# A change to a kernel

A Trainium2 kernel in Tile. Each change is traced through the code before it is run; then its result is given, and at the end why.

## The inputs

From the reference program:

~~~python
D_MODEL = 1024
BATCH = 1
SEQ = 256
DEPTH = 1
DEC_BATCH = 1
DEC_SEQ = 2048
PAST_LEN = 128
GRID_W = 64
WIN_ROWS = 8
WIN_COLS = 16
NA_HEADS = 8
NA_HEAD_DIM = D_MODEL // 16
NA_WIDTH = NA_HEADS * NA_HEAD_DIM
F_GROUPS = 8
F_GROUP_DIM = D_MODEL // 16
F_WIDTH = F_GROUPS * F_GROUP_DIM
MIX_WIDTH = NA_WIDTH + F_WIDTH
IN_WIDTH = 4 * NA_WIDTH + 2 * F_WIDTH
Q_BLOCK_COLS = 16
N_COL_BLOCKS = GRID_W // Q_BLOCK_COLS
K_SLAB_COLS = 2 * Q_BLOCK_COLS
RMS_EPS = 1e-6
NEG_INF = -1e30
kernel_name = 'hybrid_na_fourier_encoder'
_drawn_inputs = setup_inputs
def setup_inputs(seed: int = 0) -> dict:
    key = jax.random.key(seed)
    ks = jax.random.split(key, 12)
    f32 = jnp.float32
    nrm = lambda k, shp: jax.random.normal(k, shp, f32)
    return {
        'x_prompt': nrm(ks[0], (BATCH, SEQ, D_MODEL)),
        'x_sample': nrm(ks[1], (DEC_BATCH, DEC_SEQ, D_MODEL)),
        'w_in': nrm(ks[2], (DEPTH, D_MODEL, IN_WIDTH)) * D_MODEL ** -0.5,
        'rpb': nrm(ks[3], (DEPTH, NA_HEADS, 2 * WIN_ROWS - 1, 2 * WIN_COLS - 1)) * 0.5,
        'w_fourier': nrm(ks[4], (DEPTH, F_WIDTH, F_WIDTH)) * F_WIDTH ** -0.5,
        'b_fourier': nrm(ks[5], (DEPTH, F_WIDTH)) * 0.01,
        'g_pre': 1.0 + 0.1 * nrm(ks[6], (DEPTH, D_MODEL)),
        'g_na': 1.0 + 0.1 * nrm(ks[7], (DEPTH, NA_WIDTH)),
        'g_f': 1.0 + 0.1 * nrm(ks[8], (DEPTH, F_WIDTH)),
        'w_out': nrm(ks[9], (DEPTH, MIX_WIDTH, D_MODEL)) * MIX_WIDTH ** -0.5,
        'g_post': 1.0 + 0.1 * nrm(ks[10], (DEPTH, D_MODEL)),
    }
def setup_inputs(seed=0):
    import zlib
    import numpy as np
    out = dict(_drawn_inputs(seed))
    spreads = {}
    factors = {'b_fourier': 7.811}
    for name, (base, spread) in spreads.items():
        noise = np.random.default_rng([zlib.crc32(name.encode()), seed]).standard_normal(out[name].shape)
        drawn = base * np.exp(spread * noise) if base else spread * noise
        out[name] = __import__('jax').numpy.asarray(drawn.astype(out[name].dtype))
    for name, factor in factors.items():
        out[name] = (out[name] * factor).astype(out[name].dtype)
    return out
~~~

## The kernel

This version passes the check below. Parts that the changes do not touch are left out, as marked.

~~~python
from collections import deque
from contextlib import ExitStack
import numpy as np
import concourse.bacc as bacc
import concourse.bass as bass
import concourse.tile as tile
from concourse import mybir
from concourse.bass_utils import run_bass_kernel_spmd
F32 = mybir.dt.float32
F32R = mybir.dt.float32r
I32 = mybir.dt.int32
AF = mybir.ActivationFunctionType
ALU = mybir.AluOpType
PSUM = bass.MemoryType.PSUM
DRAM = bass.MemoryType.DRAM
TP, TS = 256, 2048
T = TP + TS
D = 1024
KC = 8
NA = 512
EPS = 1e-6
BIG = 1e30
NCOL = 1154
NG = 13
ORDER = [0, 1, 8, 2, 3, 4, 5, 6, 7]
LAG = 2
FS = 3
YS = 0
FN = 5
YB = 3
FR = 8
FR0 = 7
AS = 8
XP = range(3, 14, 2)
AR = 24
WS0 = 1
PB = 2
WB = 2
EB = 3
MEND = 59
SQ = 288
MJ = 0
SJ = 1
LASTN = 3
TD = 6
MAN = {mybir.EngineType.Activation, mybir.EngineType.DVE, mybir.EngineType.Pool, mybir.EngineType.SP}
def constants():
    c = {}
    c["ident"] = np.eye(128, dtype=np.float32)
    n1 = np.arange(128)
    f1 = np.zeros((128, 128))
# ... lines 52 to 145 left out
def pbc(ap, n=128):
    return bass.AP(tensor=ap.tensor, offset=ap.offset, ap=[[0, n]] + [list(d) for d in ap.ap[1:]])
def newton(nc, y, s, t):
    if y.shape[-1] == 1:
        nc.vector.scalar_tensor_tensor(out=t, in0=y, scalar=s, in1=y, op0=ALU.mult, op1=ALU.mult)
    else:
        nc.vector.tensor_tensor(out=t, in0=y, in1=y, op=ALU.mult)
        nc.vector.tensor_tensor(out=t, in0=t, in1=s, op=ALU.mult)
    nc.vector.tensor_scalar(t, t, -0.5, 1.5, ALU.mult, ALU.add)
def rsqrt_act(nc, pool, dst, ssum, n, scale):
    s = pool.tile([128, n], F32, tag="rs", name="rs")
    nc.vector.tensor_scalar(s, ssum, scale, EPS, ALU.mult, ALU.add)
    y = pool.tile([128, n], F32, tag="ry", name="ry")
    nc.scalar.activation(y, s, AF.Sqrt)
    nc.vector.reciprocal(y, y)
    t = pool.tile([128, n], F32, tag="rt", name="rt")
    newton(nc, y, s, t)
    nc.vector.tensor_tensor(out=dst, in0=y, in1=t, op=ALU.mult)
def mm3(nc, out, lh, ll, rh, rl, first, last):
    nc.tensor.matmul(out, lh, rh, start=first, stop=False)
    nc.tensor.matmul(out, lh, rl, start=False, stop=False)
    nc.tensor.matmul(out, ll, rh, start=False, stop=last)
def build(tc, A, O):
    nc = tc.nc
    es = ExitStack()
    es.enter_context(tc.manual_schedule(engines={mybir.EngineType.PE}))
    cst = es.enter_context(tc.tile_pool(name="cst", bufs=1))
    dr = es.enter_context(tc.tile_pool(name="dr", bufs=1, space=DRAM))
    qD = dr.tile([4, 128, T], F32, name="qD")
    kD = dr.tile([4, 128, T], F32, name="kD")
    vD = dr.tile([2, 36, 32, 512], F32, name="vD")
    zD = dr.tile([2, 512, T], F32, name="zD")
    ZD = dr.tile([128, 16, 512], F32, name="ZD")
    uD = dr.tile([TP, 512], F32, name="uD")
    invD = dr.tile([1, T], F32, name="invD")
    sD = dr.tile([1, T], F32, name="sD")
    oD = dr.tile([T, D], F32, name="oD")
    yD = dr.tile([2, 4, 128, T], F32, name="yD")
    woD = dr.tile([2, 2, 4, 128, D], F32, name="woD")
    ident = cst.tile([128, 128], F32, name="ident")
    ones = cst.tile([128, 1], F32, name="ones")
    nc.vector.memset(ones, 1.0)
    gpre = cst.tile([128, KC], F32, name="gpre")
    gpq = cst.tile([128, KC], F32, name="gpq")
    gmix = cst.tile([128, KC], F32, name="gmix")
    bfs = cst.tile([128, 4], F32, name="bfs")
    invt = cst.tile([128, 18], F32, name="invt")
    invu = cst.tile([128, 16], F32, name="invu")
    invf = cst.tile([128, 18], F32, name="invf")
    inva = cst.tile([128, 18], F32, name="inva")
    dnyq = cst.tile([128, 2], F32, name="dnyq")
    cm = cst.tile([128, 2, 40], F32, name="cm")
    rmask = cst.tile([128, 11], F32, name="rmask")
    pf = ExitStack()
    gp = pf.enter_context(tc.tile_pool(name="gp", bufs=NG))
    ph = ExitStack()
    hp = ph.enter_context(tc.tile_pool(name="hp", bufs=1))
    st = ph.enter_context(tc.tile_pool(name="st", bufs=2))
    ps = es.enter_context(tc.tile_pool(name="ps", bufs=3, space=PSUM))
    mmc = [0]
    def mmt(n):
        x = mmc[0] % 5 > 2
        mmc[0] += 1
        return ps.tile([128, n], F32, tag="t" if x else "a", name="mm", bufs=2 if x else 3)
    hH = hp.tile([128, KC, T], F32R, name="hH")
    hL = hp.tile([128, KC, T], F32R, name="hL")
    raw = hp.tile([128, 2, 2, 512], F32, tag="ib", name="raw")
    def gt(shape, dtype, name):
        return gp.tile(shape, dtype, tag="g", name=name)
    def load(shape, src, name):
        t = gt(shape, F32, name)
        nc.sync.dma_start(t, src)
        return t
    def split(raw, shape, g, eng):
        eng.tensor_tensor(out=raw, in0=raw, in1=g.unsqueeze(2).to_broadcast(shape), op=ALU.mult)
        wh = gt(shape, F32R, "wh")
        nc.scalar.copy(wh, raw)
        wl = gt(shape, F32R, "wl")
        nc.vector.tensor_tensor(out=wl, in0=raw, in1=wh.bitcast(F32), op=ALU.subtract)
        return wh, wl
    US = [128, 2, 512]
    def load_w(name, kp):
        nc.sync.dma_start(raw[:, kp % 2], A[name][kp])
    def w_tiles():
        return gt(US, F32R, "wh"), gt(US, F32R, "wl")
    def fold_u(kp):
        t = gt(US, F32, "uc")
        gj = raw[:, kp % 2].rearrange("p k (g j) -> p k g j", j=64)
        hgs = t.rearrange("p k (h g s) -> p k h g s", h=2, s=32)
        for k in range(2):
            nc.scalar.copy(hgs[:, k, :, :, 0], gj[:, k, :, ::32].rearrange("p g h -> p h g"))
        for h, op in ((0, ALU.add), (1, ALU.subtract)):
            nc.gpsimd.tensor_tensor(out=hgs[:, :, h, :, 1:], in0=gj[:, :, :, 1:32], in1=gj[:, :, :, 63:32:-1], op=op)
        return t
    def split_w(w, kp, ks=range(2), src=None):
        wh, wl = w
        for k in ks:
            g = gpre[:, 2 * kp + k:2 * kp + k + 1]
            r = (raw[:, kp % 2] if src is None else src)[:, k]
            nc.scalar.activation(wh[:, k], r, AF.Copy, scale=g)
            nc.vector.scalar_tensor_tensor(out=wl[:, k], in0=r, scalar=g, in1=wh[:, k].bitcast(F32),
                                           op0=ALU.mult, op1=ALU.subtract)
    def xload(c):
        return load([128, KC, 128], A["xt"][c], "xr")
    man = ExitStack()
    man.enter_context(tc.manual_schedule(engines=MAN))
    warm = cst.tile([128, 1], F32, name="warm")
    nc.scalar.activation(warm, ones, AF.Sqrt)
# ... lines 254 to 262 left out
    def x_split(c, ks=slice(0, 8)):
        xr = xs[c][:, ks]
        ts = slice(c * 128, c * 128 + 128)
        h, l = hH[:, ks, ts], hL[:, ks, ts]
        nc.scalar.copy(h, xr)
        (nc.gpsimd if c in XP else nc.vector).tensor_tensor(out=l, in0=xr, in1=h.bitcast(F32), op=ALU.subtract)
    def x_square(c):
        xr = xs[c]
        nc.scalar.activation(xr, xr, AF.Square)
        sq = st.tile([128, 128], F32, tag="sq", name="sq", bufs=4)
        nc.vector.tensor_reduce(out=sq, in_=xr.rearrange("p k t -> p t k"), axis=mybir.AxisListType.X, op=ALU.add)
        return sq
    def v_mm(c, kps):
        if c not in vps:
            vps[c] = ps.tile([128, 512], F32, tag="b", name="pv", bufs=2) if c % 7 > 4 else mmt(512)
        ts = slice(c * 128, c * 128 + 128)
        for kp in kps:
            for k in range(2):
                kk = 2 * kp + k
                mm3(nc, vps[c], hH[:, kk, ts], hL[:, kk, ts], wv[kp][0][:, k], wv[kp][1][:, k],
                    kk == 0, kk == KC - 1)
    def v_out(c):
        o = st.tile([128, 512], F32, tag="f", name="vo", bufs=3)
        nc.scalar.activation(o, vps.pop(c), AF.Copy, scale=invt[:, c:c + 1])
        nc.sync.dma_start(vD[c % 2, c // 2 * 4:c // 2 * 4 + 4].rearrange("r c e -> (r c) e"), o)
    def stats(c):
        p = ps.tile([128, 2], F32, tag="c", name="pst", bufs=1)
        for j in range(2):
            nc.tensor.matmul(p[:, j:j + 1], sqs_.pop(c + j), ones, start=True, stop=True)
        rsqrt_act(nc, st, invt[:, c:c + 2], p, 2, 1.0 / D)
    f1 = st.tile([128, 128], F32, name="f1", bufs=1)
    f1h = st.tile([128, 128], F32R, name="f1h", bufs=1)
    f1l = st.tile([128, 128], F32R, name="f1l", bufs=1)
# ... lines 296 to 301 left out
    load_w("wv", 2)
    xs.append(xload(2))
    split_w(wv[1], 1)
    x_split(1)
    load_w("wv", 3)
    xs.append(xload(3))
    split_w(wv[2], 2)
    x_split(2)
# ... lines 310 to 313 left out
    for c in range(18):
# ... lines 315 to 318 left out
        if c + 4 < 18:
            xs.append(xload(c + 4))
        if c > 2:
            v_mm(c, range(4))
        if c % 2 == 1:
            stats(c - 1)
        if c % 2 == 0 and c > 1:
            v_out(c - 2)
            v_out(c - 1)
        if c == 5:
            for t, n in ((ident, "ident"), (gmix, "gmix"), (bfs, "bf"), (dnyq, "dnyq"), (rmask, "rmask"), (f1, "f1")):
                nc.sync.dma_start(t, A[n])
            nc.sync.dma_start(cm, A["cmask"].rearrange("p (b x) -> p b x", b=2))
# ... lines 332 to 334 left out
            nc.vector.tensor_tensor(out=f1l, in0=f1, in1=f1h.bitcast(F32), op=ALU.subtract)
        if c in (11, 12):
            load_w("wu", c - 11)
        if c in (14, 16):
            uc.append(fold_u(c // 2 - 7))
            load_w("wu", c // 2 - 5)
        if c in (15, 17):
            uw.append(w_tiles())
            split_w(uw[-1], c // 2 - 7, src=uc[-1])
        if c == 17:
            nc.sync.dma_start(invD.rearrange("o (t p) -> p (o t)", p=128), invt)
            nc.sync.dma_start(invu, invD[0:1, TP:].rearrange("o (p n) -> p (o n)", n=16))
    v_out(16)
    v_out(17)
    man.close()
    pend = []
    def u_stage1(n2, uh, ul):
        pz = ps.tile([128, 512], F32, tag="b", name="pz", bufs=2)
        mm3(nc, pz, f1h, f1l, uh, ul, True, True)
        z = st.tile([128, 512], F32, tag="f", name="z", bufs=3)
        nc.vector.tensor_copy(z, pz)
        nc.sync.dma_start(ZD[:, n2, :], z)
    def u_mm(g, p, ks):
        cols = slice(g * 128, g * 128 + 128) if g < 2 else slice(TP + g - 2, T, 16)
        for k in ks:
            wh, wl = uw[k // 2]
            mm3(nc, p, hH[:, k, cols], hL[:, k, cols], wh[:, k % 2, :], wl[:, k % 2, :], k == 0, k == KC - 1)
    def u_out(g, p):
        if pend:
            u_stage1(*pend.pop())
        if g < 2:
            o = st.tile([128, 512], F32, tag="f", name="uo", bufs=3)
            nc.scalar.activation(o, p, AF.Copy, scale=invt[:, g:g + 1])
            nc.sync.dma_start(uD[g * 128:g * 128 + 128, :], o)
            return
        n2 = g - 2
        uh = st.tile([128, 512], F32R, tag="fh", name="uh", bufs=2)
        nc.scalar.activation(uh, p, AF.Copy, scale=invu[:, n2:n2 + 1])
        ul = st.tile([128, 512], F32R, tag="ul", name="ul", bufs=1)
        nc.vector.scalar_tensor_tensor(out=ul, in0=p, scalar=invu[:, n2:n2 + 1], in1=uh.bitcast(F32),
                                       op0=ALU.mult, op1=ALU.subtract)
        pend.append((n2, uh, ul))
    BS = [128, KC, 128]
    uw += [w_tiles() for x in range(2)]
    for gs in (range(4), *((g,) for g in range(4, 14)), range(14, 18)):
        ps_ = [mmt(512) for g in gs]
        for g, p in zip(gs, ps_):
            u_mm(g, p, range(4))
        if gs[0] == 0:
            for x in (2, 3):
                split_w(uw[x], x, src=fold_u(x))
            inv_bc = hp.tile([128, T], F32, tag="ib", name="inv_bc")
            nc.sync.dma_start(inv_bc, pbc(invD[0:1, :]))
        if gs[0] == 14:
            nraw = load(BS, A["wz"][0], "wr")
            nw = split(nraw, BS, gpre, nc.gpsimd)
        for g, p in zip(gs, ps_):
            u_mm(g, p, range(4, 8))
            u_out(g, p)
    CH = [slice(0, 256)] + [slice(TP + 512 * i, TP + 512 * i + 512) for i in range(4)]
    for b in range(16):
# ... lines 396 to 400 left out
        if b % 2 == 0:
            wraw = load([128, D], A["wo"][hf, c], "wr")
        else:
            g = gmix[:, hf * 4 + c:hf * 4 + c + 1]
            oh = gt([128, D], F32R, "wh")
            nc.scalar.activation(oh, wraw, AF.Copy, scale=g)
            ol = gt([128, D], F32R, "wl")
            nc.vector.scalar_tensor_tensor(out=ol, in0=wraw, scalar=g, in1=oh.bitcast(F32), op0=ALU.mult,
                                           op1=ALU.subtract)
            nc.sync.dma_start(woD[hf, 0, c], oh.bitcast(F32))
            nc.sync.dma_start(woD[hf, 1, c], ol.bitcast(F32))
        rows = slice(blk * 128, blk * 128 + 128)
        for cs in CH:
# ... lines 414 to 419 left out
            f = st.tile([128, 512], F32, tag="f", name="f", bufs=3)
# ... lines 421 to 426 left out
            else:
                for i in range(2):
                    half = lambda a: a.rearrange("p (a b r c) -> p a b r c", b=2, r=4, c=32)[:, :, i]
                    nc.vector.tensor_tensor(
                        out=f[:, :n].rearrange("p (a r b c) -> p a r b c", r=4, b=2, c=32)[:, :, :, i],
                        in0=half(p[:, :n]), in1=half(inv_bc[:, cs]), op=ALU.mult)
            if kind < 2:
                nc.scalar.activation(f[:, :n], f[:, :n], AF.Silu)
# ... lines 435 to 437 left out
    def load_z(gq):
        r = []
        for j in range(2):
            z = gt([128, 2, 512], F32, "zg")
            for i in range(2):
                g8 = (gq * 4 + 2 * j + i) * 8
                nc.sync.dma_start(z[:, i, :], ZD[g8:g8 + 8].rearrange("o n c -> (o n) c"))
            r += [z[:, 0, :], z[:, 1, :]]
        return r
    def load_d(j):
        return load([128, 8, 128], A["d2"][:, 8 * j:8 * j + 8, :], "d2")
# ... lines 449 to 453 left out
    kp = es.enter_context(tc.tile_pool(name="kp", bufs=2, side="right"))
    tp = es.enter_context(tc.tile_pool(name="tp", bufs=1, side="right"))
    jl = es.enter_context(tc.tile_pool(name="jl", bufs=3, side="right"))
    pq_ = ExitStack()
    sqp = pq_.enter_context(tc.tile_pool(name="sqp", bufs=1, side="right"))
    sqs = sqp.tile([128, T], F32, name="sqs")
    ab = pf.enter_context(tc.tile_pool(name="ab", bufs=1))
    ptb = [ps.tile([128, 512], F32, tag="t", name="ptb", bufs=2) for i in range(2)]
# ... lines 462 to 464 left out
    sm = pg.enter_context(tc.tile_pool(name="smF", bufs=1))
    f256 = sm.tile([128, 2, 258], F32, name="f256")
    nc.sync.dma_start(f256, A["f256"])
    up = sm.tile([128, 2, 512], F32, name="up")
    nc.sync.dma_start(up, uD.rearrange("(t p) c -> p t c", p=128))
    cs2 = sm.tile([128, 2, 64], F32, name="cs2")
    nc.sync.dma_start(cs2, A["cs"])
    c32 = sm.tile([128, 4, 96], F32, name="c32")
    nc.sync.dma_start(c32, A["c32"])
    wf = sm.tile([128, 4, 512], F32, name="wf")
    nc.sync.dma_start(wf, A["wf"])
    AB = []
    for m in range(2):
        AB.append([ab.tile([128, 2, NCOL], F32R, name=f"ab{x}{m}") for x in "hl"])
    a32 = ab.tile([96, NCOL], F32R, name="a32")
    AC = [[x[:, c % 2] for x in AB[c // 2]] for c in range(4)]
    def split_ps(dh, dl, src):
        nc.scalar.copy(dh, src)
        nc.vector.tensor_tensor(out=dl, in0=src, in1=dh.bitcast(F32), op=ALU.subtract)
    def dft(p, c, pairs):
        sts = [(p[32 * r:32 * r + 32], slice(256, 512, 8)) for r in range(3)] if c == 4 else \
            [(p, slice(c * 128, c * 128 + 128))]
        for out, cols in sts:
            for x, (z, d) in enumerate(pairs):
                nc.tensor.matmul(out, z[:, cols], d, start=x == 0, stop=x == len(pairs) - 1)
    def split_ab(c, view, p):
        if c < 4:
            split_ps(view(AC[c][0]), view(AC[c][1]), p)
        else:
            nc.scalar.copy(view(a32), p)
            lo = view(a32[64:96])
            nc.vector.tensor_tensor(out=lo, in0=p[64:96], in1=lo.bitcast(F32), op=ALU.subtract)
    def stage2(gq, zg, c):
# ... lines 498 to 500 left out
        p = ps.tile([np_, 4, 64], F32, tag="c" if x else "b", name="pab", bufs=1 if x else 2)
# ... lines 502 to 505 left out
        if gq == 0:
            p = ps.tile([np_, 1], F32, tag="a", name="pny")
            dft(p, c, [(zg[0], dnyq[:, m:m + 1])])
            split_ab(c, lambda a: a[:, 1024:1025], p)
        if gq == 2:
            p = ps.tile([np_, 129], F32, tag="a", name="pup")
            dft(p, c, [(up[:, t], f256[:, t, 129 * m:129 * m + 129]) for t in range(2)])
            split_ab(c, lambda a: a[:, 1025:1154], p)
    PQ = []
    w32 = ab.tile([96, 512], F32R, name="w32")
    def pq(m):
        h = gt([128, 2, 512], F32R, "pqh")
        l = gt([128, 2, 512], F32R, "pql")
        for c in range(2):
            p = ps.tile([128, 512], F32, tag="a", name="ppq")
            for x in range(2):
                nc.tensor.matmul(p[64 * x:64 * x + 64], cs2[:, m, :], wf[:, 2 * c + x, :], start=True, stop=True)
            split_ps(h[:, c], l[:, c], p)
        PQ.append((h, l))
    def pq32():
        p = ps.tile([96, 512], F32, tag="a", name="ppq")
        for c in range(4):
            nc.tensor.matmul(p, c32[:, c], wf[:, c], start=c == 0, stop=c == 3)
        nc.scalar.copy(w32, p)
        nc.vector.tensor_tensor(out=w32[32:64], in0=p[32:64], in1=w32[32:64].bitcast(F32), op=ALU.subtract)
# ... lines 531 to 540 left out
    KQ = T // 4
    def load_k(pr):
        kh = kp.tile([128, T], F32R, tag="kh", name="kh")
        kl = kp.tile([128, T], F32R, tag="kl", name="kl")
        return kh, kl
    def fetch_k(kk, pr, x):
        ts = slice(x * (T // 2), (x + 1) * (T // 2))
        nc.sync.dma_start(kk[1][:, ts].bitcast(F32), kD[pr, :, ts])
    def split_k(kk, x):
        ts = slice(x * KQ, (x + 1) * KQ)
        nc.scalar.copy(kk[0][:, ts], kk[1][:, ts].bitcast(F32))
        nc.gpsimd.tensor_tensor(out=kk[1][:, ts], in0=kk[1][:, ts].bitcast(F32), in1=kk[0][:, ts].bitcast(F32),
                                op=ALU.subtract)
    def load_t(pr):
        tt = tp.tile([128, 2, 2, 480], F32, tag="tt", name="tt")
        return tt, [(tt, A["tt"][pr])]
    def mask_t(tt, b, h):
        v = tt[:, b, h].rearrange("p (i x) -> p i x", x=40)
        nc.gpsimd.tensor_tensor(out=v, in0=cm[:, b].unsqueeze(1).to_broadcast([128, 12, 40]), in1=v,
                                op=ALU.subtract)
    def mask_i(ti, tt, b, h):
        nc.gpsimd.tensor_tensor(out=ti[:, b, h].rearrange("p (i x) -> p i x", x=40),
                                in0=tt[:, b, h, :440].rearrange("p (i x) -> p i x", x=40),
                                in1=rmask.unsqueeze(2).to_broadcast([128, 11, 40]), op=ALU.add)
    vmain = {}
    def get_v(pr, key):
        if (pr, key) not in vmain:
            t = jl.tile([128, 2, 128], F32, tag="vm", name="vm", bufs=6)
            blk = key % 9
            nc.sync.dma_start(t, vD[:, 4 * blk:4 * blk + 4, :, pr * 128:pr * 128 + 128]
                              .rearrange("b r c e -> (r c) b e"))
            vmain[pr, key] = t
        return vmain[pr, key]
    def units_of(pr):
        units = []
        for rb in ORDER:
# ... lines 577 to 586 left out
            for b in range(2):
                units.append((g, b))
        return units
    def prep(g):
        rb, pr = g["rb"], g["pr"]
        cs = slice(pr * 128, pr * 128 + 128)
        ts = slice(rb * 256, rb * 256 + 256)
        qh = jl.tile([128, 256], F32R, tag="qh", name="qh", bufs=3)
        ql = jl.tile([128, 256], F32R, tag="ql", name="ql", bufs=3)
        nc.sync.dma_start(ql.bitcast(F32), qD[pr, :, ts])
        g["qh"], g["ql"] = qh, ql
        g["v"] = [get_v(pr, x) for x in g["blks"]]
        ve = jl.tile([88, 2, 128], F32, tag="ve", name="ve", bufs=3)
        for b in range(2):
            c0 = 0 if b == 0 else 24
            nc.sync.dma_start(ve[:8 * g["nr"], b, :], vD[1 - b, g["k0"]:g["k0"] + g["nr"], c0:c0 + 8, cs])
        g["ve"] = ve
        za = jl.tile([128, 256], F32, tag="za", name="za", bufs=3)
        nc.sync.dma_start(za, zD[1, cs, ts])
        g["za"] = za
    def split_q(g):
        qh, ql = g["qh"], g["ql"]
        nc.scalar.copy(qh, ql.bitcast(F32))
        nc.gpsimd.tensor_tensor(out=ql, in0=ql.bitcast(F32), in1=qh.bitcast(F32), op=ALU.subtract)
    U = [units_of(pr) for pr in range(4)]
# ... lines 612 to 617 left out
    tin = tp.tile([128, 2, 2, 440], F32, tag="ti", name="ti")
    for d, x in jobs:
        nc.sync.dma_start(d, x)
    for b in range(2):
        for h in range(2):
            mask_t(ttn, b, h)
            mask_i(tin, ttn, b, h)
    prep(U[0][0][0])
    prep(U[0][2][0])
    split_q(U[0][0][0])
    pg = ExitStack()
    sm = pg.enter_context(tc.tile_pool(name="smY", bufs=2))
    sqy = pq_.enter_context(tc.tile_pool(name="sqy", bufs=1, side="right"))
    m0 = sm.tile([128, 1], F32, name="m0", bufs=1)
    y0 = sqy.tile([128, 2, 4, 128], F32, name="y0")
    fn = []
    for e in range(4):
        Y = sqy.tile([128, T], F32, tag="Y", name="Y", bufs=1)
        for ti in (2, 0, 1):
            n = 386 if ti == 2 else 384
            cs = slice(384 * ti, 384 * ti + n)
            p1 = ps.tile([128, 512], F32, tag="a", name="py1")
            p2 = ps.tile([128, 512], F32, tag="b", name="py2", bufs=2)
            es_ = slice(e * 128, e * 128 + 128)
            for m, p in ((0, p1), (1, p2)):
                if m == 0:
                    nc.tensor.matmul(p[:, :n], w32[:, es_], a32[:, cs], start=True, stop=False)
                for c in range(2):
                    mm3(nc, p[:, :n], PQ[m][0][:, c, es_], PQ[m][1][:, c, es_],
                        AB[m][0][:, c, cs], AB[m][1][:, c, cs], m == 1 and c == 0, c == 1)
            t1 = sm.tile([128, 386], F32, tag="t1", name="t1", bufs=3)
            nc.scalar.activation(t1[:, :n], p1[:, :n], AF.Identity, bias=bfs[:, e:e + 1])
            if e == 0 and ti == 2:
                nc.scalar.activation(m0, t1[:, 0:1], AF.Exp, scale=0.0)
            def comb(out, sl, op, view=None):
                a, b = t1[:, sl], p2[:, sl]
                if view is not None:
                    a, b = view(a), view(b)
                nc.vector.tensor_tensor(out=out, in0=a, in1=b, op=op)
# ... lines 657 to 659 left out
            l0 = 1 if ti else 0
            Y3 = Y[:, TP:].rearrange("p (k l) -> p k l", l=128)
            comb(Y3[:, k20:k20 + nk, l0:64], slice(0, nk * 64), ALU.subtract, lambda a: v3(a)[:, :, l0:64])
            kend = 15 - k20 - nk
            comb(Y3[:, 15 - k20:kend if kend >= 0 else None:-1, 127:64:-1], slice(0, nk * 64), ALU.add,
                 lambda a: v3(a)[:, :, 1:64])
            Yt = Y[:, TP:].rearrange("p (k l) -> p k l", l=64)
            col = lambda a: a.rearrange("p (k l) -> p k l", l=64)[:, :, 0:1]
            if ti == 0:
# ... lines 669 to 674 left out
            else:
                comb(Yt[:, 9:17:2, 0:1], slice(0, 256), ALU.subtract, col)
                comb(Yt[:, 23:15:-2, 0:1], slice(0, 256), ALU.add, col)
                comb(Y[:, TP + 1024:TP + 1025], slice(256, 257), ALU.subtract)
                comb(Y[:, 0:129], slice(257, 386), ALU.subtract)
                comb(Y[:, 255:128:-1], slice(258, 385), ALU.add)
                nc.sync.dma_start(yD[1, e, :, :TP], Y[:, :TP])
            if e == 3 and ti == 2:
                sq = sm.tile([128, SQ], F32, tag="sqf", name="sqf", bufs=2)
                nc.scalar.activation(sq[:, :TP], Y[:, :TP], AF.Square)
                nc.vector.tensor_tensor(out=sqs[:, :TP], in0=sqs[:, :TP], in1=sq[:, :TP], op=ALU.add)
                nc.gpsimd.tensor_tensor(out=y0[:, 0, 3], in0=Y[:, :128], in1=y0[:, 1, 3], op=ALU.mult)
            if e == 2 and ti == 2:
                nc.sync.dma_start(y0[:, 0, :3], yD[1, :3, :, :128].rearrange("c p t -> p c t"))
                nc.sync.dma_start(y0[:, 1], zD[0, :, :128].rearrange("(c p) t -> p c t", p=128))
            if e == 2 and ti == 0:
                nc.gpsimd.tensor_tensor(out=y0[:, 0, :3], in0=y0[:, 0, :3], in1=y0[:, 1, :3], op=ALU.mult)
            if e == 3 and ti == 1:
                p = ps.tile([128, 18], F32, tag="c", name="pfn", bufs=1)
                for t in range(2):
                    nc.tensor.matmul(p[:, t:t + 1], sqs[:, t * 128:t * 128 + 128], ones, start=True, stop=True)
                fn.append(p)
        if e < 3:
            nc.sync.dma_start(yD[1, e, :, TP:], Y[:, TP:])
        for i in range(T // SQ):
            ts = slice(i * SQ, i * SQ + SQ)
            if e == 0:
                nc.scalar.activation(sqs[:, ts], Y[:, ts], AF.Square)
            elif e < 3:
                sq = sm.tile([128, SQ], F32, tag="sqf", name="sqf", bufs=2)
                nc.scalar.activation(sq, Y[:, ts], AF.Square)
                (nc.vector if e == 2 and i % 2 else nc.gpsimd).tensor_tensor(out=sqs[:, ts], in0=sqs[:, ts], in1=sq,
                                                                             op=ALU.add)
    pg.close()
    pf.close()
    order = ExitStack()
    order.enter_context(tc.manual_schedule(engines=MAN))
    pt = ExitStack()
    jp = pt.enter_context(tc.tile_pool(name="jp", bufs=2))
    sm = pt.enter_context(tc.tile_pool(name="smA", bufs=2))
    ysq = sm.tile([128, T], F32, name="ysq", bufs=1)
    wo1 = [sm.tile([128, 2, 4, 512], F32R, tag=f"wo{n}", name="wo1", bufs=1) for n in range(2)]
    ox = []
    def ox_alloc():
        n = len(ox)
        ox.append(sm.tile([128, 4, D], F32, tag=f"wo{n}", name="ox", bufs=1))
    def wo_rhs(half, x, c, n):
        return wo1[n][:, x, c] if half else WO[x][:, c, n * 512:n * 512 + 512]
    gpb = sm.tile([128, D], F32, name="gpb", bufs=1)
    def f_norm(j):
        if j == 0:
            fn.append(ps.tile([128, 18], F32, tag="a", name="pfn", bufs=3))
        for t in range(2 + 4 * j, 6 + 4 * j):
            nc.tensor.matmul(fn[0][:, t:t + 1], sqs[:, t * 128:t * 128 + 128], ones, start=True, stop=True)
        if j == 3:
            rsq_ops(invf[:, 2:], fn[0][:, 2:18], 16, 1.0 / 512, None)
    tiles = [{"t": t, "half": 1} for t in range(18)]
    tiles += [{"t": 2 * rb + j, "half": 0} for rb in ORDER for j in range(2)]
    for a, b in zip(tiles, tiles[1:]):
        a["next"], b["prev"] = b, a
    for j, d in enumerate(tiles[18:]):
        d["j"] = j
    def ys_load(d):
        t, half = d["t"], d["half"]
        ts = slice(t * 128, t * 128 + 128)
        n = 4 if half else 3
        if half and t == 0:
            d["raw"], d["z"] = y0[:, 0], y0[:, 1]
            return
        d["raw"] = sm.tile([128, 4, 128], F32, tag="yr", name="yr")
        nc.sync.dma_start(d["raw"][:, :n], yD[half, :n, :, ts].rearrange("c p t -> p c t"))
        if half:
            d["z"] = sm.tile([128, 4, 128], F32, tag="yz", name="yz", bufs=1)
            nc.sync.dma_start(d["z"], zD[0, :, ts].rearrange("(c p) t -> p c t", p=128))
    def ys_mul(d):
        if d["half"] and d["t"]:
            nc.gpsimd.tensor_tensor(out=d["raw"], in0=d["raw"], in1=d["z"], op=ALU.mult)
    def ys_split(d):
        n = 4 if d["half"] else 3
        h = sm.tile([128, 4, 128], F32R, tag="yh", name="yh")
        l = sm.tile([128, 4, 128], F32R, tag="yl", name="yl")
        d["h"], d["l"] = h, l
        nc.scalar.copy(h[:, :n], d["raw"][:, :n])
        nc.vector.tensor_tensor(out=l[:, :n], in0=d["raw"][:, :n], in1=h[:, :n].bitcast(F32), op=ALU.subtract)
        if "last" in d:
            ys_last(d)
    def ys_last(d):
        h, l, src = d["h"], d["l"], d["last"]
        nc.scalar.copy(h[:, 3], src)
        nc.vector.tensor_tensor(out=l[:, 3], in0=src, in1=h[:, 3].bitcast(F32), op=ALU.subtract)
    def of_load(d):
        t = d["t"]
        d["of"] = ox[0][:, d["j"] % 4]
        nc.sync.dma_start(d["of"], oD[t * 128:t * 128 + 128, :])
    def xt_load(d):
        t = d["t"]
        d["xt"] = ox[1][:, d["j"] % 4]
        nc.sync.dma_start(d["xt"], A["xn"][t * 128:t * 128 + 128, :])
    def f_evac(d, n, p):
        t = d["t"]
        if n == 0:
            d["o"] = sm.tile([128, D], F32, tag="xt", name="ofs")
        o = d["o"]
        ns = slice(n * 512, n * 512 + 512)
        if n:
            nc.scalar.activation(o[:, ns], p, AF.Copy, scale=invf[:, t:t + 1])
            nc.sync.dma_start(oD[t * 128:t * 128 + 128, :], o)
        else:
            nc.vector.tensor_scalar(o[:, ns], p, invf[:, t:t + 1], None, ALU.mult)
    def a_norm(rb):
        p = ps.tile([128, 128], F32, tag="c", name="pna", bufs=1)
        for j in range(2):
            t = 2 * rb + j
            nc.tensor.matmul(p[:, j:j + 1], ysq[:, t * 128:t * 128 + 128], ones, start=True, stop=True)
        rsq_ops(inva[:, 2 * rb:2 * rb + 2], p[:, :2], 2, 1.0 / 512, None)
        dq.append(lambda: normed.add(rb))
    def a_evac(d, n, p):
        t = d["t"]
        tr = slice(t * 128, t * 128 + 128)
        if n == 0:
            d["sa"] = sm.tile([128, 4], F32, tag="sa", name="sa")
        of, xt, sa = d["of"], d["xt"], d["sa"]
        ns = slice(n * 512, n * 512 + 512)
        nc.vector.scalar_tensor_tensor(out=of[:, ns], in0=p, scalar=inva[:, t:t + 1], in1=of[:, ns],
                                       op0=ALU.mult, op1=ALU.add)
        jk = sm.tile([128, 512], F32, tag="jk", name="jk", bufs=1)
        nc.scalar.activation(jk, of[:, ns], AF.Square, accum_out=sa[:, n:n + 1])
        nc.gpsimd.tensor_tensor(out=of[:, ns], in0=of[:, ns], in1=gpb[:, ns], op=ALU.mult)
        if n == 0:
            d["open"] = True
            if "next" in d:
                dq.append(lambda: nc.vector.tensor_scalar(sa[:, 2:3], sa[:, 0:1], 1.0 / D, EPS, ALU.mult, ALU.add))
        else:
            rsq_ops(sa[:, 3:4], sa[:, 1:2], 1, 1.0 / D, sa[:, 2:3])
            for x in range(2):
                dq.append(lambda x=x: a_out(d, x))
    def last_piece(d):
        t = d["t"]
        tr = slice(t * 128, t * 128 + 128)
        of, xt, sa = d["of"], d["xt"], d["sa"]
        V = nc.vector
        for q in range(2):
            p = ps.tile([128, 256], F32, tag="a", name="pl", bufs=3)
            ns = slice(512 + q * 256, 768 + q * 256)
            for j in range(12):
                c, x = divmod(j, 3)
                nc.tensor.matmul(p, (d["l"] if x == 2 else d["h"])[:, c], WO[x == 1][:, c, ns], start=j == 0,
                                 stop=j == 11)
            if q == 0:
                while len(dq) > 1:
                    dstep(1)
            V.scalar_tensor_tensor(out=of[:, ns], in0=p, scalar=inva[:, t:t + 1], in1=of[:, ns],
                                   op0=ALU.mult, op1=ALU.add)
            jk = sm.tile([128, 512], F32, tag="jk", name="jk", bufs=1)
            nc.scalar.activation(jk[:, :256], of[:, ns], AF.Square, accum_out=sa[:, 1 + 2 * q:2 + 2 * q])
            nc.gpsimd.tensor_tensor(out=of[:, ns], in0=of[:, ns], in1=gpb[:, ns], op=ALU.mult)
            dstep(1)
# ... lines 832 to 834 left out
        r = sm.tile([128, 4], F32, tag="sr", name="sr", bufs=1)
# ... lines 836 to 844 left out
    def a_out(d, x):
        t = d["t"]
        tr = slice(t * 128, t * 128 + 128)
        of, xt, sa = d["of"], d["xt"], d["sa"]
        ns = slice(512 * x, 512 * x + 512)
        nc.vector.scalar_tensor_tensor(out=xt[:, ns], in0=of[:, ns], scalar=sa[:, 3:4], in1=xt[:, ns],
                                       op0=ALU.mult, op1=ALU.add)
        nc.sync.dma_start(O["yo"][tr, ns], xt[:, ns])
        if x:
            del d["open"]
    fq = deque((d, n) for d in tiles for n in range(2))
    cur = []
    late = []
# ... lines 858 to 862 left out
    def dstep(k=2):
        while k and dq:
            dq.popleft()()
            k -= 1
    def rsq_ops(dst, ssum, n, scale, add):
        V = nc.vector
        c = {}
        def half_step(k):
# ... lines 871 to 880 left out
            else:
                o = dst if k == 4 else sm.tile([128, n], F32, tag="dy%d" % n, name="dy")
                V.tensor_tensor(out=o, in0=y, in1=t, op=ALU.mult)
                c["y"] = o
        def sqrt():
            c["t"] = sm.tile([128, n], F32, tag="dt%d" % n, name="dt")
            c["y"] = sm.tile([128, n], F32, tag="di%d" % n, name="dr")
            c["s"] = sm.tile([128, n], F32, tag="ds%d" % n, name="ds")
            if n == 1:
                V.scalar_tensor_tensor(out=c["s"], in0=ssum, scalar=scale, in1=add, op0=ALU.mult, op1=ALU.add)
            else:
                V.tensor_scalar(c["s"], ssum, scale, EPS, ALU.mult, ALU.add)
            nc.scalar.activation(c["y"], c["s"], AF.Sqrt)
        if done[0]:
            if n == 1:
                dq.append(sqrt)
            else:
                sqrt()
            dq.append(lambda: V.reciprocal(c["y"], c["y"]))
            for k in (0, 2, 4) if n == 1 else (0, 1, 2, 4):
                dq.append(lambda k=k: half_step(k))
            return
        def first():
            c["s"] = sm.tile([128, n], F32, tag="ds%d" % n, name="ds")
            c["i"] = sm.tile([128, n], I32, tag="di%d" % n, name="di")
            c["t"] = sm.tile([128, n], F32, tag="dt%d" % n, name="dt")
            c["y"] = c["i"].bitcast(F32)
            if n == 1:
                V.scalar_tensor_tensor(out=c["s"], in0=ssum, scalar=scale, in1=add, op0=ALU.mult, op1=ALU.add)
            else:
                V.tensor_scalar(c["s"], ssum, scale, EPS, ALU.mult, ALU.add)
        if n == 1:
            dq.append(first)
        else:
            first()
        dq.append(lambda: V.tensor_scalar(c["i"], c["s"].bitcast(I32), 1, None, ALU.logical_shift_right))
        dq.append(lambda: V.tensor_scalar(c["i"], c["i"], -1, 0x5F3759DF, ALU.mult, ALU.add))
        for r in range(3):
            for k in (0, 2, 3 + (r == 2)) if n == 1 else (0, 1, 2, 3 + (r == 2)):
                dq.append(lambda k=k: half_step(k))
    def fill(k):
        while k > 0:
            if not cur:
                if not fq:
                    return
                d, n = fq[0]
                if n == 0 and not d["half"] and "last" not in d:
                    return
                fq.popleft()
                e = d.get("next")
                if n == 1 and e:
                    if not man[0]:
                        dstep()
                    if not e["half"]:
                        while "open" in d["prev"].get("prev", d):
                            dstep()
                        if d["half"]:
                            late.extend((e, e["next"]))
                            ox_alloc()
                            for x in late:
                                of_load(x)
                        elif "next" in e:
                            of_load(e["next"])
                            xt_load(e["next"])
                x = done[0] and n
                cur.append([d, n, 0, ps.tile([128, 512], F32, tag="a" if x else "b", name="po", bufs=3 if x else 2)])
            d, n, j, p = cur[0]
            half, t = d["half"], d["t"]
            e = d.get("next")
            if n == 0 and j == MJ and e:
                ys_mul(e)
                if "next" in e:
                    ys_load(e["next"])
            if n == 1 and j == SJ and e:
                ys_split(e)
            ns = slice(n * 512, n * 512 + 512)
            c, x = divmod(j, 3)
            lh = d["l"] if x == 2 else d["h"]
            nc.tensor.matmul(p, lh[:, c], wo_rhs(half, int(x == 1), c, n), start=j == 0, stop=j == 11)
            k -= 1
            cur[0][2] += 1
            if j == 11:
                cur.pop()
                if late:
                    ox_alloc()
                while late:
                    xt_load(late.pop(0))
                while not half and t // 2 not in normed:
                    if not dq:
                        a_norm(an.popleft()[0])
                    dstep()
                if man[0]:
                    if n:
                        while len(dq) > 2:
                            dstep(1)
                    else:
                        dstep(TD)
                (f_evac if half else a_evac)(d, n, p)
                if man[0] and n:
                    dstep(1)
    cnt = [0]
    def scores(u):
# ... lines 983 to 986 left out
        sp = [ps.tile([128, 440], F32, tag="a", name="s", bufs=3) for h in range(2)]
        for x in range(3):
            q = g["ql" if x == 2 else "qh"]
            for h in range(2):
                hs = slice(64 * h, 64 * h + 64)
                nc.tensor.matmul(sp[h][:, :n], q[hs, 128 * b:128 * b + 128],
                                 kk[x == 1][hs, g["k0"]:g["k0"] + nr, 24 * b:24 * b + 40],
                                 start=x == 0, stop=x == 2)
        w = jp.tile([128, 2, 440], F32, tag="w", name="w", bufs=WB)
        m = jp.tile([128, 8], F32, tag="m", name="m", bufs=4)
# ... lines 997 to 1004 left out
    def soft(u):
# ... lines 1006 to 1009 left out
        e = jp.tile([128, 2, 440], F32, tag="e", name="e", bufs=EB)
# ... lines 1011 to 1019 left out
    def chunks(g):
        nr = g["nr"]
        res = []
        for j, v in enumerate(g["v"]):
            res.append((128 * j, min(128, nr * 32 - 128 * j), v))
        res.append((nr * 32, nr * 8, g["ve"]))
        return res
    def transp(u):
        ch = chunks(u["g"])
        n = len(ch) * 128
        o = jp.tile([128, 2, 512], F32, tag="pt", name="pt", bufs=PB)
        for h in range(2):
            for j, (c0, nk, v) in enumerate(ch):
                nc.tensor.transpose(ptb[h][:nk, j * 128:j * 128 + 128], u["e"][:, h, c0:c0 + nk], ident)
            if h == 0 or (u["pr"] == 3 and u["b"] == 0):
                nc.scalar.copy(o[:, h, :n], ptb[h][:, :n])
            else:
# ... lines 1037 to 1039 left out
    def pv(u):
        g, b, pr = u["g"], u["b"], u["pr"]
        p = ps.tile([128, 128], F32, tag="c", name="pv", bufs=1)
        ch = chunks(g)
        for j, (c0, nk, v) in enumerate(ch):
            for h in range(2):
                hs = slice(64 * h, 64 * h + 64)
                nc.tensor.matmul(p[hs, :], v[:nk, b, hs], u["pt"][:nk, h, j * 128:j * 128 + 128],
                                 start=j == 0, stop=j == len(ch) - 1)
        rb = g["rb"]
        r3 = lambda a: a.rearrange("p (r c) -> p r c", c=64)[:, :, 32 * b:32 * b + 32]
        ts = slice(rb * 256, rb * 256 + 256)
        p3 = p.rearrange("p (r c) -> p r c", c=32)[:, :, ::-1]
        if b == 0:
            g["y"] = jp.tile([128, 256], F32, tag="y", name="y", bufs=YB)
# ... lines 1055 to 1059 left out
        else:
            sq = jp.tile([128, 4, 32], F32, tag="sqa", name="sqa", bufs=2)
            nc.scalar.activation(sq, p3, AF.Square)
            nc.gpsimd.tensor_tensor(out=r3(ysq[:, ts]), in0=r3(ysq[:, ts]), in1=sq, op=ALU.add)
        if b == 1:
            if pr < 3:
                nc.sync.dma_start(yD[0, pr, :, ts], g["y"])
            else:
                for d in tiles[18:]:
                    if d["t"] // 2 == rb:
                        d["last"] = g["y"][:, (d["t"] % 2) * 128:(d["t"] % 2) * 128 + 128]
                        if "h" in d:
                            ys_last(d)
                an.append((rb, s))
    UU = [dict(pr=pr, g=g, b=b) for pr in range(4) for g, b in U[pr]]
    NU = len(UU) // 4
    WO = []
    KK = {0: knext}
    TT, TI = {0: ttn}, {0: tin}
    sq3 = pq_.enter_context(tc.tile_pool(name="sq3", bufs=1, side="right")).tile([128, T], F32, name="sq3")
    for s in range(len(UU) + LAG + 2):
        pr, i = divmod(s, NU)
        if s == 0:
            for c in range(4):
                for x in range(2):
                    nc.sync.dma_start(wo1[0][:, x, c].bitcast(F32), woD[1, x, c, :, :512])
        if s < len(UU) and UU[s]["b"] == 0 and s + 4 < len(UU):
            prep(UU[s + 4]["g"])
        if s < len(UU) and UU[s]["b"] == 1 and s + 1 < len(UU):
            split_q(UU[s + 1]["g"])
        if pr < 3:
            if i == 3:
                KK[pr + 1] = load_k(pr + 1)
            if i in (3, 5):
                fetch_k(KK[pr + 1], pr + 1, (i - 3) // 2)
            if i in (8, 9, 10, 11):
                split_k(KK[pr + 1], i - 8)
            if i == 7:
                TT[pr + 1], tjobs = load_t(pr + 1)
                nc.sync.dma_start(*tjobs[0])
        if s == 1:
            ys_load(tiles[1])
            for c in range(4):
                for x in range(2):
                    nc.sync.dma_start(wo1[1][:, x, c].bitcast(F32), woD[1, x, c, :, 512:])
        if s == 2:
            nc.sync.dma_start(yD[1, 3, :, TP:], Y[:, TP:])
        if s == 0:
            ys_load(tiles[0])
        if s == MEND:
            order.close()
        if s == NU:
            nc.sync.dma_start(gpb, pbc(A["gpost"]))
        if s == 3 * NU - 8:
            wp = pt.enter_context(tc.tile_pool(name="wp", bufs=1, side="right"))
            WO.extend(wp.tile([128, 4, D], F32R, name="w0%d" % x) for x in range(2))
        if 3 * NU - 8 <= s < 3 * NU:
            y = s - 3 * NU + 8
            nc.sync.dma_start(WO[y % 2][:, y // 2].bitcast(F32), woD[0, y % 2, y // 2])
        if s < len(UU):
            scores(UU[s])
        else:
            done[0] = True
        if s == len(UU):
            nc.scalar.activation(warm, UU[-1]["m"][:, 2:3], AF.Sqrt)
        if 0 < s <= len(UU):
            soft(UU[s - 1])
        if s == YS + 1:
            ys_split(tiles[0])
            rsq_ops(invf[:, :2], fn.pop()[:, :2], 2, 1.0 / 512, None)
        if pr == 0 and FN - 4 <= i < FN - 1:
            ts = slice(TP + (i + 4 - FN) * 683, min(TP + (i + 5 - FN) * 683, T))
            nc.scalar.activation(sq3[:, ts], Y[:, ts], AF.Square)
        if pr == 0 and FN - 3 <= i < FN:
            ts = slice(TP + (i + 3 - FN) * 683, min(TP + (i + 4 - FN) * 683, T))
            nc.vector.tensor_tensor(out=sqs[:, ts], in0=sqs[:, ts], in1=sq3[:, ts], op=ALU.add)
        if pr == 0 and FN <= i < FN + 4:
            f_norm(i - FN)
        nf = 0
        if s >= FS:
            nf = (FR if s % 3 else FR0) if s < 3 * NU + AS else AR
            fill(nf // 2)
        if an and an[0][1] < s:
            a_norm(an.popleft()[0])
        j = s - LAG
        if 0 <= j < len(UU):
            transp(UU[j])
        fill(nf - nf // 2)
        j = s - LAG - 1
        if 0 <= j < len(UU):
            pv(UU[j])
        if s == FN + 4:
            dstep(99)
            pq_.close()
        if pr < 3 and 14 <= i < 18:
            mask_t(TT[pr + 1], (i - 14) // 2, (i - 14) % 2)
        if 0 < pr < 4 and i in (1, 2, 3, 4):
            if i == 1:
                TI[pr] = tp.tile([128, 2, 2, 440], F32, tag="ti", name="ti")
# ... lines 1159 to 1163 left out
    order.enter_context(tc.manual_schedule(engines=MAN))
# ... lines 1165 to 1171 left out
def kernel(**inputs):
    arrays = {**layout({k: np.asarray(v) for k, v in inputs.items()}), **constants()}
    nc = bacc.Bacc("TRN2", target_bir_lowering=False, num_devices=1, dynamic_dma_scratch_size=1024)
    A = {k: nc.dram_tensor(k, v.shape, mybir.dt.from_np(v.dtype), kind="ExternalInput").ap()
         for k, v in arrays.items()}
    O = {"yo": nc.dram_tensor("yo", (T, D), F32, kind="ExternalOutput").ap()}
    with tile.TileContext(nc) as tc:
        build(tc, A, O)
    r = run_bass_kernel_spmd(nc, [arrays], core_ids=[0])
    y = np.asarray(r.results[0]["yo"])
    return y[:TP].reshape(1, TP, D), y[TP:].reshape(1, TS, D)
~~~

## The check

Each version is built for the chip and then run in the instruction-level simulator with its race detector on. The run must end, and the outputs must be finite and agree with the reference within bounds. A version can fail by a data race, a semaphore race, a deadlock, NaN or inf, wrong values, a read of memory that it has not written, or a refusal by the build. The simulator fills memory that was never written with NaN and refuses most reads of bytes that still belong to an earlier tile. Tile gives a tile its slot at its first write; tiles of one tag take their slots in the order in which the code first writes them, while other ready work may be reordered; a deadlock over slots is found when the kernel is built.

## Change 1, to the kernel above

~~~diff
--- before.py
+++ after.py
@@ -24,7 +24,7 @@
 NG = 13
 ORDER = [0, 1, 8, 2, 3, 4, 5, 6, 7]
 LAG = 2
-FS = 3
+FS = 1
 YS = 0
 FN = 5
 YB = 3
@@ -197,7 +197,7 @@
     cm = cst.tile([128, 2, 40], F32, name="cm")
     rmask = cst.tile([128, 11], F32, name="rmask")
     pf = ExitStack()
-    gp = pf.enter_context(tc.tile_pool(name="gp", bufs=NG))
+    gp = es.enter_context(tc.tile_pool(name="gp", bufs=NG))
     ph = ExitStack()
     hp = ph.enter_context(tc.tile_pool(name="hp", bufs=1))
     st = ph.enter_context(tc.tile_pool(name="st", bufs=2))
@@ -341,9 +341,6 @@
         if c in (15, 17):
             uw.append(w_tiles())
             split_w(uw[-1], c // 2 - 7, src=uc[-1])
-        if c == 17:
-            nc.sync.dma_start(invD.rearrange("o (t p) -> p (o t)", p=128), invt)
-            nc.sync.dma_start(invu, invD[0:1, TP:].rearrange("o (p n) -> p (o n)", n=16))
     v_out(16)
     v_out(17)
     man.close()
@@ -381,6 +378,12 @@
         for g, p in zip(gs, ps_):
             u_mm(g, p, range(4))
         if gs[0] == 0:
+            p18 = ps.tile([18, 128], F32, tag="c", name="p18", bufs=1)
+            nc.tensor.transpose(p18, invt, ident)
+            t18 = st.tile([18, 128], F32, name="t18", bufs=1)
+            nc.vector.tensor_copy(t18, p18)
+            nc.sync.dma_start(invD.rearrange("o (t p) -> (o t) p", p=128), t18)
+            nc.sync.dma_start(invu, invD[0:1, TP:].rearrange("o (p n) -> p (o n)", n=16))
             for x in (2, 3):
                 split_w(uw[x], x, src=fold_u(x))
             inv_bc = hp.tile([128, T], F32, tag="ib", name="inv_bc")
@@ -624,6 +627,12 @@
             mask_i(tin, ttn, b, h)
     prep(U[0][0][0])
     prep(U[0][2][0])
+    wo1 = [[gt([128, 2, 512], F32R, "wo1") for c in range(4)] for n in range(2)]
+    for n in range(2):
+        for c in range(4):
+            nc.sync.dma_start(wo1[n][c].bitcast(F32),
+                              woD[1, :, c, :, n * 512:n * 512 + 512].rearrange("x p d -> p x d"))
+    prep(U[0][4][0])
     split_q(U[0][0][0])
     pg = ExitStack()
     sm = pg.enter_context(tc.tile_pool(name="smY", bufs=2))
@@ -632,7 +641,7 @@
     y0 = sqy.tile([128, 2, 4, 128], F32, name="y0")
     fn = []
     for e in range(4):
-        Y = sqy.tile([128, T], F32, tag="Y", name="Y", bufs=1)
+        Y = sqy.tile([128, T], F32, tag="Y", name="Y", bufs=2)
         for ti in (2, 0, 1):
             n = 386 if ti == 2 else 384
             cs = slice(384 * ti, 384 * ti + n)
@@ -713,13 +722,8 @@
     jp = pt.enter_context(tc.tile_pool(name="jp", bufs=2))
     sm = pt.enter_context(tc.tile_pool(name="smA", bufs=2))
     ysq = sm.tile([128, T], F32, name="ysq", bufs=1)
-    wo1 = [sm.tile([128, 2, 4, 512], F32R, tag=f"wo{n}", name="wo1", bufs=1) for n in range(2)]
-    ox = []
-    def ox_alloc():
-        n = len(ox)
-        ox.append(sm.tile([128, 4, D], F32, tag=f"wo{n}", name="ox", bufs=1))
     def wo_rhs(half, x, c, n):
-        return wo1[n][:, x, c] if half else WO[x][:, c, n * 512:n * 512 + 512]
+        return wo1[n][c][:, x] if half else WO[x][:, c, n * 512:n * 512 + 512]
     gpb = sm.tile([128, D], F32, name="gpb", bufs=1)
     def f_norm(j):
         if j == 0:
@@ -764,16 +768,16 @@
         nc.vector.tensor_tensor(out=l[:, 3], in0=src, in1=h[:, 3].bitcast(F32), op=ALU.subtract)
     def of_load(d):
         t = d["t"]
-        d["of"] = ox[0][:, d["j"] % 4]
+        d["of"] = gt([128, D], F32, "of")
         nc.sync.dma_start(d["of"], oD[t * 128:t * 128 + 128, :])
     def xt_load(d):
         t = d["t"]
-        d["xt"] = ox[1][:, d["j"] % 4]
+        d["xt"] = gt([128, D], F32, "xt")
         nc.sync.dma_start(d["xt"], A["xn"][t * 128:t * 128 + 128, :])
     def f_evac(d, n, p):
         t = d["t"]
         if n == 0:
-            d["o"] = sm.tile([128, D], F32, tag="xt", name="ofs")
+            d["o"] = gt([128, D], F32, "ofs")
         o = d["o"]
         ns = slice(n * 512, n * 512 + 512)
         if n:
@@ -936,7 +940,6 @@
                             dstep()
                         if d["half"]:
                             late.extend((e, e["next"]))
-                            ox_alloc()
                             for x in late:
                                 of_load(x)
                         elif "next" in e:
@@ -961,8 +964,6 @@
             cur[0][2] += 1
             if j == 11:
                 cur.pop()
-                if late:
-                    ox_alloc()
                 while late:
                     xt_load(late.pop(0))
                 while not half and t // 2 not in normed:
@@ -1076,14 +1077,10 @@
     WO = []
     KK = {0: knext}
     TT, TI = {0: ttn}, {0: tin}
-    sq3 = pq_.enter_context(tc.tile_pool(name="sq3", bufs=1, side="right")).tile([128, T], F32, name="sq3")
+    sq3 = sqy.tile([128, T], F32, tag="Y", name="sq3", bufs=2)
     for s in range(len(UU) + LAG + 2):
         pr, i = divmod(s, NU)
-        if s == 0:
-            for c in range(4):
-                for x in range(2):
-                    nc.sync.dma_start(wo1[0][:, x, c].bitcast(F32), woD[1, x, c, :, :512])
-        if s < len(UU) and UU[s]["b"] == 0 and s + 4 < len(UU):
+        if 0 < s < len(UU) and UU[s]["b"] == 0 and s + 4 < len(UU):
             prep(UU[s + 4]["g"])
         if s < len(UU) and UU[s]["b"] == 1 and s + 1 < len(UU):
             split_q(UU[s + 1]["g"])
@@ -1099,10 +1096,7 @@
                 nc.sync.dma_start(*tjobs[0])
         if s == 1:
             ys_load(tiles[1])
-            for c in range(4):
-                for x in range(2):
-                    nc.sync.dma_start(wo1[1][:, x, c].bitcast(F32), woD[1, x, c, :, 512:])
-        if s == 2:
+        if s == 0:
             nc.sync.dma_start(yD[1, 3, :, TP:], Y[:, TP:])
         if s == 0:
             ys_load(tiles[0])
~~~

### Trace

1. Diff, in order.
 - `FS` goes from 3 to 1: `fill` starts at s=1.
 - `gp` (tag "g", 13 slots) moves from `pf` to `es`.
 - The `invD`/`invu` DMAs leave c==17. They return in the u loop behind a transpose into `p18` (PSUM tag "c") and a copy to `t18`.
 - `wo1` becomes eight "g" tiles, and `prep(U[0][4][0])` moves ahead of the s loop.
 - `Y` gets bufs=2, and `sq3` becomes a "Y" tile.
 - `ox` and `ox_alloc` go; `of`, `xt` and `ofs` become "g" tiles.
 - The `yD[1, 3]` store moves from s==2 to s==0.

2. Is the transpose legal and right? `invt` is [128,18] F32, `ident` is F32 and was loaded at c==5, and the output is [18,128] in PSUM. VectorE copies it to SBUF, so no DMA touches PSUM. `"o (t p) -> (o t) p"` puts row t, column p at t*128+p, the old layout. The last `stats(16)` precedes it in code. Tile's dependency tracking orders the `invD` write before the `invu` and `inv_bc` reads. Values agree.

3. PSUM banks: a=3, t=2, b=2, c=1 make 8. `p18` reuses "c" after the `stats` tile, whose readers are in `rsqrt_act`. Nothing grows.

4. SBUF in the first phase, from printed tiles:
 - `hH`+`hL` 147456, "ib" 9216, `gp` 13*4096=53248.
 - `st`: f 6144, fh 4096, ul 2048, sq 2048, f1 trio 1536, rs/ry/rt 192, `t18` 512.
 - `cst` 1472.
 The sum is 227968 bytes. Against 229376 less the kernel's declared 1024 of scratch, 228352, at most 384 are left. Lines left out could hold more tiles, so this is a small residual risk, not a finding.

5. SBUF in the attention phase: `gp` adds 53248, while the two "wo" tags (32768) and "xt" (8192) go, a net +12288. The right side is even: `sq3` 9216 leaves as a pool and the second "Y" slot adds 9216. Printed pools total about 214720 plus some 3 KB of small tiles, and the later `wp` phase is 1024 more. More than 5 KiB is free.

6. Are there enough "g" slots? When `wo1` is allocated, PQ holds 4 and `wo1` takes 8, giving 12 of 13. PQ ends with the e loop. During the Fourier half, 8 `wo1` plus two or so `ofs` fit. At the hand-over, `wo1[0]` is finished after t=17 n=0, so `of`/`xt` for two tiles find slots. Later at most about four tiles hold `of` and `xt`, which is 8. This closes by count.

7. "Y": e=0..3 alternate over two slots. `sq3` is the fifth tile and takes e=2's slot, whose readers (the `yD` store and the Squares) are finished or waited on. Slot release orders it, and e=3's `Y` remains live for `sq3`'s input. `pq_.close()` at s=9 comes after both.

8. `prep`: the old s==0 call was for `UU[4]["g"]`, which is `U[0][4][0]`. The new guard is `0 < s`, with one call ahead of the loop. It runs once, and "qh" has 3 buffers for groups 0, 2 and 4. Fine.

9. `FS=1`: does each evacuation still follow its norm in code? `f_evac` reads `invf[:, t:t+1]`. Columns 2..17 are written only by `rsq_ops(invf[:, 2:], ...)`, called from `f_norm(3)`. With FN=5, `FN <= i < FN + 4` puts that at s=8. As `done[0]` is False and n=16, it runs `first()` at once and appends 2 + 3*4 = 14 closures to `dq`. The write to `dst` is `k == 4`, the last of them. The certain flush is `if s == FN + 4: dstep(99)`, at the end of s=9.

10. Count of `fill` matmuls, 8 when s%3 is nonzero and 7 otherwise: s=1: 8, s=2: 16, s=3: 23, s=4: 31, s=5: 39, s=6: 46, s=7: 54, s=8: 62. Every (tile, n) takes 12. Tile 0 ends at 24, tile 1 at 48, and tile 2 n=0 evacuates at matmul 60. At s=8 the first `fill(4)` reaches 58 and the second reaches 62. So `f_evac(tiles[2], 0, p)` is issued inside the second fill of s=8.

11. Could the 14 closures have drained by then? `soft` and `scores` come before `f_norm(3)` in s=8, so their hidden lines cannot help. The first fill, matmuls 55..58, takes no new entry from `fq`, so its `dstep()` does not fire. `transp` has three lines left out, from the `else` that copies the second half on; they are not guessed at, but a `dstep()` for each half there would drain 4 closures. At j==11 the `normed` loop is skipped since half is 1, and `if man[0]` gives at most `dstep(TD)`, 6 closures. At least four remain, the write to `dst` last.

12. With FS=3 the same count is s=3: 7, 4: 15, 5: 23, 6: 30, 7: 38, 8: 46, 9: 53, 10: 61. Matmul 60 falls in s=10, after `dstep(99)`. That explains why the earlier version was sound: the shift of two steps loses exactly this.

13. What does the early read see? The n=0 branch is `nc.vector.tensor_scalar(o[:, ns], p, invf[:, t:t+1], ...)` with t=2. `invf` is a bufs=1 constant tile and only columns 0:2 were written. Tile records dependencies in traced order, so a later write becomes a write-after-read and cannot feed this read. The read meets bytes never written, on every schedule. NaN would then spread into `oD` rows 256..383.

14. Columns 0:2: `rsq_ops` is queued at s=1 and tile 0 evacuates at matmul 12, in the first fill of s=2. Whether 14 closures drain by then depends on lines left out of `soft` and `scores`. It may be the same fault earlier.

15. Forecast: the transpose, the slots and the Y double-buffering look sound, and the first-phase space is only a residual risk. The certain fault is `f_evac` for tile 2 reading `invf[:, 2:3]` before any write of it, a read of unwritten memory whose NaN would be the visible symptom.

Verdict before the run: it reads memory that it has not written, or goes out of bounds (chance of passing: 5 in 100).

### Result

The version read memory that it had not written, or went out of bounds.

~~~text
RuntimeError: Attempt to read data for sbuf tensor invf_82 (id: 14) accessed memory that's uninitialized
~~~

## Trying a fix

Steps 9 to 13 found it: the message names `invf`, the tensor that `f_evac` reads before the queued write to `dst`; step 14's columns 0:2 may fail first. Both come from `FS = 1`, so restoring that one line mends both and leaves the rest of the change.

~~~diff
--- before.py
+++ after.py
@@ -25,5 +25,5 @@
 ORDER = [0, 1, 8, 2, 3, 4, 5, 6, 7]
 LAG = 2
-FS = 1
+FS = 3
 YS = 0
 FN = 5
~~~

With `FS = 3` matmul 60 falls in s=10, after `dstep(99)` at s=9, and tile 0 evacuates at matmul 12, in s=4, as in the passing version. The "g" tiles, the early `wo1` loads, the transpose and the two "Y" slots stay. The remaining risk is theirs: 384 bytes of counted space in the first phase and slot waits on 13 "g" buffers, hidden until now only if they show after the build. Chance of passing: 84 in 100.

The patched version passed the check.

The run confirms that the fault goes with `FS = 1` and that the rest of the change passes in the simulator; the patched version was not run on a chip. The patch cures by order but gives up the earlier start of `fill`. Draining `dq` after each of the two `invf` calls of `rsq_ops` is another place to mend, which was not tried. The forecast's "384 bytes of counted space" was no open risk: the failing version had already been built.

## Why change 1 failed

Tile orders accesses as traced, so a read traced before its write gets old bytes. Before the change the later start of `fill` put the flush of the queued closures ahead of tile 2's evacuation, and gave tile 0's closures more steps to drain. A chip would scale with whatever those bytes hold, so it would be harmed too.

The trace in hindsight. The forecast was right. Steps 9 to 11 decided the verdict, and their matmul counts hold on recount. Step 15 is false in "whose NaN would be the visible symptom", and so is step 13 in "NaN would then spread into `oD` rows 256..383": the simulator stopped at the read with "uninitialized". Step 11 partly rests on left-out lines of `transp`. Step 14 stays open: the message gives no column, so tile 0's read may have come first. The build got through, which settles the space doubt of step 4. The patched version keeps the new transpose, the "g" tiles and the two "Y" slots, and its pass bears out steps 2, 6 and 7 in the simulator.

To carry over. When a change moves the start of work that is paced by a step counter, recount at which step each consumer is issued and whether the deferred closure that writes its operand has been issued by then.
